# A change to a kernel

A Trainium2 kernel in Tile. Each change is traced through the code before it is run; then its result is given, and at the end why.

## The inputs

From the reference program:

~~~python
D_MODEL = 1024
BATCH = 1
SEQ = 2048
DEPTH = 1
HEAD_DIM = 64
N_ATTN_HEADS = 8
N_HGRN_HEADS = 8
ATTN_WIDTH = N_ATTN_HEADS * HEAD_DIM
HGRN_WIDTH = N_HGRN_HEADS * HEAD_DIM
MIX_WIDTH = ATTN_WIDTH + HGRN_WIDTH
IN_PROJ_WIDTH = 3 * ATTN_WIDTH + 4 * HGRN_WIDTH
DILATED_CONFIGS = ((128, 1), (512, 4), (2048, 16))
ATTN_BLOCK = 128
HGRN_CHUNK = 32
N_GROUPS = 4
EXPERTS_PER_GROUP = 8
N_EXPERTS = N_GROUPS * EXPERTS_PER_GROUP
EXPERT_TOP_K = 2
D_EXPERT = 512
MOE_BLOCK = 128
EPS = 1e-6
kernel_name = "hybrid_dilated_attn_hgrn2_hmoe"
_drawn_inputs = setup_inputs
def setup_inputs(seed: int = 0) -> dict:
    key = jax.random.key(seed)
    ks = jax.random.split(key, 16)
    f32 = jnp.float32
    nrm = lambda k, shape, scale: jax.random.normal(k, shape, f32) * scale
    L = DEPTH
    return {
        "x": jax.random.normal(ks[0], (BATCH, SEQ, D_MODEL), f32),
        "norm1_g": 1.0 + nrm(ks[1], (L, D_MODEL), 0.05),
        "w_in": nrm(ks[2], (L, D_MODEL, IN_PROJ_WIDTH), D_MODEL ** -0.5),
        "attn_norm_g": 1.0 + nrm(ks[3], (L, ATTN_WIDTH), 0.05),
        "hgrn_gamma": nrm(ks[4], (L + 1, HGRN_WIDTH), 0.1),
        "hgrn_norm_g": 1.0 + nrm(ks[5], (L, HGRN_WIDTH), 0.05),
        "w_out": nrm(ks[6], (L, MIX_WIDTH, D_MODEL), MIX_WIDTH ** -0.5),
        "norm2_g": 1.0 + nrm(ks[7], (L, D_MODEL), 0.05),
        "w_group": nrm(ks[8], (L, D_MODEL, N_GROUPS), D_MODEL ** -0.5),
        "b_group": nrm(ks[9], (L, N_GROUPS), 0.01),
        "w_router": nrm(ks[10], (L, D_MODEL, N_EXPERTS), D_MODEL ** -0.5),
        "b_router": nrm(ks[11], (L, N_EXPERTS), 0.01),
        "w_gate": nrm(ks[12], (L, N_EXPERTS, D_MODEL, D_EXPERT), D_MODEL ** -0.5),
        "w_up": nrm(ks[13], (L, N_EXPERTS, D_MODEL, D_EXPERT), D_MODEL ** -0.5),
        "w_down": nrm(ks[14], (L, N_EXPERTS, D_EXPERT, D_MODEL), D_EXPERT ** -0.5),
        "norm_f_g": 1.0 + nrm(ks[15], (D_MODEL,), 0.05),
    }
def setup_inputs(seed=0):
    import zlib
    import numpy as np
    out = dict(_drawn_inputs(seed))
    spreads = {}
    factors = {'hgrn_gamma': 3.522, 'b_group': 5.21, 'b_router': 4.602}
    for name, (base, spread) in spreads.items():
        noise = np.random.default_rng([zlib.crc32(name.encode()), seed]).standard_normal(out[name].shape)
        drawn = base * np.exp(spread * noise) if base else spread * noise
        out[name] = __import__('jax').numpy.asarray(drawn.astype(out[name].dtype))
    for name, factor in factors.items():
        out[name] = (out[name] * factor).astype(out[name].dtype)
    return out
~~~

## The kernel

This version passes the check below. Parts that the changes do not touch are left out, as marked.

~~~python
from contextlib import ExitStack, nullcontext
from itertools import chain
import numpy as np
import concourse.bass as bass
import concourse.tile as tile
from concourse import mybir
from concourse._compat import with_exitstack
F32 = mybir.dt.float32
F32R = mybir.dt.float32r
F16 = mybir.dt.float16
BF16 = mybir.dt.bfloat16
I32 = mybir.dt.int32
U32 = mybir.dt.uint32
AF = mybir.ActivationFunctionType
OP = mybir.AluOpType
AX = mybir.AxisListType
PSUM = bass.MemoryType.PSUM
S = 2048
DM = 1024
NT = S // 128
KT = DM // 128
# ... lines 22 to 34 left out
    same = ch[:, None] == ch[None, :]
# ... lines 36 to 73 left out
NE = 32
FIXED = 1
LATE = 2
PRE = 4
RAW = 6
HS = 11
DS = 8
HD = 14
NEVER = -3.0e38
NL = 40
NB = NE + LATE
RW = "tile"
LAG = 3
AHEAD = 250
YROWS = S + 256
# ... lines 89 to 96 stand in the diff
        want = mean * (len(order) + 1) - total
        r = min(left, key=lambda r: (abs(caps[r] - want), r))
        left.remove(r)
        order.append(r)
        total += caps[r]
    return order + last
class Step:
    def __init__(self, fn, cost, after=(), at=0):
        self.fn, self.cost, self.after, self.at, self.end = fn, cost, list(after), at, None
class Runner:
    def __init__(self):
        self.t = 0.0
    def run(self, streams, until=None):
        while any(streams) if until is None else any(u.end is None for u in until):
            best = None
            for s in streams:
                if not s or any(d.end is None for d, _ in s[0].after):
# ... lines 114 to 118 left out
                if best is None or ready < best[0]:
# ... lines 120 to 136 left out
        with self.tc.high_priority(offset=AHEAD):
            f(self, E)
    return gen if f.__code__.co_flags & 0x20 else plain
class Layer:
    def __init__(self, tc, aps, dbg=None):
        self.tc, self.nc, self.aps, self.dbg = tc, tc.nc, aps, dbg or {}
    def setup(self, ctx):
        tc, nc = self.tc, self.nc
        _, off = shape_tables()
# ... lines 146 to 148 left out
    def load_consts(self, pool, a, b, name):
        _, off = shape_tables()
        t = pool.tile([128, b - a], F32, name=name)
        self.nc.sync.dma_start(t, self.aps['cst'][:, a:b])
        self.c.update({k: t[:, o - a:o - a + w] for k, (o, w) in off.items() if a <= o < b})
    def rsqrt(self, out, ss, n, scale, pool, mul=1.0):
# ... lines 155 to 157 left out
        nc.vector.tensor_scalar(v, ss, scale, EPS, op0=OP.mult, op1=OP.add)
        nc.scalar.activation(y, v, AF.Ln)
        self.root = nc.scalar.activation(y, y, AF.Exp, scale=-0.5).ins
# ... lines 161 to 167 left out
    def x_events(self, xp, sp):
# ... lines 169 to 171 left out
        x2d = self.aps['x'][0]
        _, off = shape_tables()
        X = {}
        def load(n):
            if n < NT:
                xt = X[n] = xp.tile([128, DM], F32, name="xt", bufs=8)
                nc.sync.dma_start(xt, x2d[n * 128:n * 128 + 128])
        def scaled(n):
            xt = X[n]
            ss = sp.tile([128, 1], F32, name="ss")
            junk = xp.tile([128, DM], BF16, name="xjunk", bufs=1)
            with self.tc.issue_after(self.root) if 0 < n < 3 else nullcontext():
                nc.scalar.activation(junk, xt, AF.Square, accum_out=ss)
            rs = sp.tile([128, 1], F32, name="rs")
            self.rsqrt(rs, ss, 1, 1.0 / DM, sp, mul=XSC)
            return rs
        def normed(n):
            nc.vector.tensor_scalar(X[n], X[n], scaled(n), None, op0=OP.mult)
        def step(n):
            if n == 0:
                for i in range(6):
                    load(i)
                for i in range(2):
                    normed(i)
# ... lines 196 to 198 left out
            if n + 2 < NT:
                normed(n + 2)
            for h in range(2):
                pt = self.psum([128, 4, 128], ("S", "hg")[h], (2, 2)[h])
                for k in range(4):
                    kk = 4 * h + k
                    nc.tensor.transpose(pt[:, k, :], X[n][:, kk * 128:(kk + 1) * 128], c['ident'])
                ds = (slice(None), slice(4 * h, 4 * h + 4), slice(n % 4 * 128, n % 4 * 128 + 128))
                xh, xl = self.XH[n // 4][ds], self.XL[n // 4][ds]
                nc.scalar.activation(xh, pt, AF.Copy)
                nc.vector.tensor_sub(xl, pt, xh)
        return [Step(lambda n=n: step(n), 900, at=6500 + 2700 * n) for n in range(NT)]
    def w_raw(self, col, own=True):
        nc = self.nc
        if own and self.rawpool is not None:
            raw = self.rawpool.tile([128, KT, 128], F32, name="wraw0", bufs=3)
            nc.scalar.dma_start(raw, self.aps['w_in'][0, :, col:col + 128].rearrange("(t p) c -> p t c", p=128))
        else:
            raw = self.wpool.tile([128, KT, 128], F32, name="wraw", bufs=2)
            nc.sync.dma_start(raw, self.aps['w_in'][0, :, col:col + 128].rearrange("(t p) c -> p t c", p=128))
# ... lines 219 to 240 left out
        nc.scalar.activation(wh, raw, AF.Copy, scale=sc[:, 0:1])
# ... lines 242 to 256 left out
    def h_weight_steps(self, p, W, first):
# ... lines 258 to 264 left out
        def scale():
# ... lines 266 to 358 left out
    def scores(self, D, B, br, blk):
# ... lines 360 to 363 left out
        W = 128 * nk
# ... lines 365 to 371 left out
        mx = self.asm.tile([128, 2], F32, name="mx")
# ... lines 373 to 379 left out
        nm = orow[:, 128:130]
        nc.vector.tensor_tensor(nm, mx, f[:, 2:4], op=OP.mult)
        halves = self.ap_.tile([128, 1024], F16, name="Ps", bufs=2)[:, 0:4 * W]
        hv = halves.rearrange("p (x h w) -> p x h w", x=2, h=2)
# ... lines 384 to 427 left out
    def combine(self, p, blk, rows, D):
# ... lines 429 to 436 left out
        nm = [t[:, :, 128:130] for t in parts]
        s = [t[:, :, 130:132] for t in parts]
        mn = sm.tile([128, 2, 2], F32, name="mn")
        nc.vector.tensor_tensor(mn, nm[0], nm[1], op=OP.min)
        nc.vector.tensor_tensor(mn, mn, nm[2], op=OP.min)
# ... lines 442 to 481 left out
    def h_tile(self, H, W, n, part):
        nc = self.nc
        q, i = n // 4, n % 4
        if i == 0 and part == 0:
            H['hq', q] = self.hp.tile([128, 4, 512], F32, name="hq", bufs=2)
# ... lines 487 to 498 left out
    def exp_set(self):
        ins = self.nc.scalar.preload_act_table_set('natural_log_exp_and_others')
        self.tc.keep_in_program_order(ins)
        return ins
    def quad_steps(self, p, q, H, ready):
        nc, c, hp = self.nc, self.c, self.hp
        L = {}
        def gates():
# ... lines 507 to 510 left out
            L['key'] = hp.tile([128, 4, 128], F32, name="key", bufs=1)
# ... lines 512 to 552 left out
        def states():
# ... lines 554 to 568 left out
            last = even[:, 0]
            for j in range(1, 9):
# ... lines 571 to 573 left out
                last = d
# ... lines 575 to 594 left out
        def outputs():
# ... lines 596 to 609 left out
            ss = self.asm.tile([128, 8], F32, name="hss")
            nc.vector.tensor_reduce(ss, sq.rearrange("p n (h d) -> p (n h) d", h=2), axis=AX.X, op=OP.add)
            rs = self.asm.tile([128, 8], F32, name="hrs")
# ... lines 613 to 627 left out
    def phase_a(self, ctx, pairs=range(NPAIR)):
# ... lines 629 to 633 left out
        _, off = shape_tables()
        pools, early = ExitStack(), ExitStack()
        def pool(name, bufs=1, stack=pools, **kw):
            return stack.enter_context(tc.tile_pool(name=name, reuse_waits=RW, bufs=bufs, **kw))
        with pools:
# ... lines 639 to 656 left out
            A, F, H, G = [], [], [], []
            D = [dict(vd=vd[p % 2]) for p in range(NPAIR)]
            W = [dict() for p in range(NPAIR)]
            with tc.manual_schedule(engines={mybir.EngineType.PE}):
                p = pairs[0]
                run = Runner()
                with tc.tile_pool(name="xin", reuse_waits=RW, bufs=1) as xp, tc.tile_pool(name="xs", reuse_waits=RW, bufs=2) as sp:
                    self.rawpool = xp
                    X = self.x_events(xp, sp)
# ... lines 666 to 677 left out
                for i, p in enumerate(pairs):
# ... lines 679 to 685 left out
                    last = self.hgrn_steps(p, W[p], h0, F, H)
# ... lines 687 to 698 left out
        for j, nm in ((2, "v"), (0, "q"), (1, "k")):
# ... lines 700 to 763 left out
    def hgrn_steps(self, p, W, w, F, H):
        last, hs = {}, {}
# ... lines 766 to 781 left out
    def b_weights(self, pool, first, free):
        nc, aps = self.nc, self.aps
# ... lines 784 to 788 left out
        def piece(k):
            raw = self.wpool.tile([128, KT, 128], F32, name="wraw", bufs=2).rearrange("p t c -> p (t c)")
            nc.sync.dma_start(raw, aps['w_out'][0, 128 * k:128 * k + 128, :])
# ... lines 792 to 796 left out
        def scale():
# ... lines 798 to 807 left out
        out.append(Step(scale, 110, [(out[-1], 25000)] if first else []))
        return out + [Step(lambda k=k: split(k), 0, free[k // 4]) for k in range(KT)]
    def b_mix(self, t, halves, T, bs, junk):
        nc, m = self.nc, t['m']
        nc.sync.dma_start(t['x'], self.aps['x'][0, t['rows']])
        ss = bs.tile([128, 2], F32, name="bss")
        for i in range(2):
            nc.scalar.activation(junk, m[:, 512 * i:512 * i + 512], AF.Square, accum_out=ss[:, i:i + 1])
        tot = bs.tile([128, 1], F32, name="btot")
        nc.vector.tensor_scalar(tot, ss[:, 1:2], 513.0, None, op0=OP.add)
        sc = bs.tile([128, 2], F32, name="bsc")
        self.power(tot, sc, bs.tile([128, 1], I32, name="we"))
        rs = bs.tile([128, 1], F32, name="brs")
        self.rsqrt(rs, ss[:, 0:1], 1, 1.0 / 512, bs)
        nc.vector.tensor_mul(rs, rs, sc[:, 0:1])
        t['inv'] = bs.tile([128, 1], F32, name="binv")
        nc.vector.tensor_mul(t['inv'], sc[:, 1:2], self.inv)
        for i, f in enumerate((rs, sc[:, 0:1])):
            cs = slice(512 * i, 512 * i + 512)
            nc.scalar.activation(halves[:, cs], m[:, cs], AF.Copy, scale=f)
# ... lines 828 to 831 left out
    def b_first(self, ready):
        self.T = [dict(n=n, rows=slice(128 * n, 128 * n + 128)) for n in range(NT)]
# ... lines 834 to 843 left out
    def b_early(self, ready, mix):
        tc, nc, c, aps = self.tc, self.nc, self.c, self.aps
        self.x2 = tc.dram_tile([YROWS, DM], F32, name="x2d")
        self.h2 = tc.dram_tile([S, DM], F32, name="h2d")
        def pool(name, bufs, **kw):
            return self.bright.enter_context(tc.tile_pool(name=name, reuse_waits=RW, bufs=bufs, side="right", **kw))
# ... lines 850 to 852 left out
        g2 = bp.tile([128, DM], F32, name="g2", bufs=1)
        src = aps['norm2_g'][0]
        nc.sync.dma_start(g2, bass.AP(tensor=src.tensor, offset=src.offset, ap=[[0, 128], [1, DM]]))
        T = self.T
        def router():
# ... lines 858 to 863 left out
            nc.sync.dma_start(wr[:, :, 0:4], aps['w_group'][0].rearrange("(t p) g -> p t g", p=128))
            nc.sync.dma_start(wr[:, :, 8:NL], aps['w_router'][0].rearrange("(t p) g -> p t g", p=128))
            nc.sync.dma_start(gc, aps['norm2_g'][0].rearrange("(t p) -> p t", p=128))
# ... lines 867 to 874 left out
        def load(t):
# ... lines 876 to 878 left out
            x = t['x'] = self.bpool[n % 4 == 3 < n].tile([128, DM], F32, name="xb", bufs=(3, 1)[n % 4 == 3 < n])
# ... lines 880 to 882 left out
        def project(t, h, between=None):
            cs = slice(512 * h, 512 * h + 512)
# ... lines 885 to 897 left out
        def normed(t):
            xt = t['x']
            nc.sync.dma_start(self.x2[t['rows']], xt)
            if t['n'] < 2:
                nc.sync.dma_start(self.x2[S + 128 * t['n']:S + 128 * t['n'] + 128], xt)
            if 'ss2' in t:
                ss2 = square(t, slice(512, DM))
                nc.vector.tensor_add(ss2, ss2, t['ss2'])
            else:
                ss2 = square(t, slice(0, DM))
            rs2 = t['rs2'] = bs.tile([128, 1], F32, name="brs2")
            self.rsqrt(rs2, ss2, 1, 1.0 / DM, bs)
            if t['n'] < HD:
                rx = bs.tile([128, 1], F32, name="brx")
                nc.vector.tensor_scalar(rx, rs2, XSC, None, op0=OP.mult)
                halves = bp.tile([128, 2 * DM], F16, name="hh", bufs=1)
                nc.scalar.activation(halves[:, 0:DM], xt, AF.Copy, scale=rx)
                nc.vector.scalar_tensor_tensor(halves[:, DM:2 * DM], xt, rx, halves[:, 0:DM], op0=OP.mult, op1=OP.subtract)
                t['hh'] = halves
            if t['n'] < NT - 1:
# ... lines 918 to 928 stand in the diff
        def first(n):
            project(T[n], 0)
        def second(n):
            project(T[n], 1)
            normed(T[n])
        def middle(n):
            if n == 1:
                fetch(T[3])
# ... lines 937 to 955 left out
            if n >= 3:
                for _ in range(2):
                    next(self.loads, None)
            if n == NT - 1:
                for _ in self.loads:
                    pass
            if n:
                self.b_hidden(T[n - 1], 1)
        def end():
            t = T[NT - 1]
            def between():
                t['ss2'] = square(t, slice(0, 512))
                self.b_hidden(t, 0)
                self.b_logits(NT - 1)
            with tc.high_priority(offset=AHEAD):
                project(t, 1, between)
                normed(t)
# ... lines 973 to 987 left out
    def b_turn(self, pool, tag, bufs, src, h):
# ... lines 989 to 992 left out
        return pt, slice(4 * h, 4 * h + 4)
    def b_hidden(self, t, h):
# ... lines 995 to 998 left out
        last = h == 1 and t['n'] == NT - 1
        pt, hs = self.b_turn(self.bps[not last], ("ht", "mt")[last], 2 - last, t['x'], h)
        self.nc.scalar.activation(t['hT'][:, hs], pt, AF.Copy)
# ... lines 1002 to 1016 left out
    def b_logits(self, n):
# ... lines 1018 to 1029 left out
        else:
            for k in range(KT):
                nc.tensor.matmul(pl, hT[:, k], self.wr[:, k], start=(k == 0), stop=(k == KT - 1))
            nc.vector.scalar_tensor_tensor(self.LG[:, t['n']], pl, t['rs2'], self.br, op0=OP.mult, op1=OP.add)
        for a, b in ROUTE:
            if b == n:
# ... lines 1036 to 1039 left out
                with self.tc.high_priority(offset=AHEAD):
# ... lines 1041 to 1043 left out
                    if b:
                        self.later.setdefault(b, []).append(lambda g=g: [None for _ in g])
                    else:
                        self.late = g
    def route_tail(self):
        g = self.tail
        next(g)
        for _ in self.late:
            pass
# ... lines 1053 to 1055 left out
    def phase_b(self, ctx):
# ... lines 1057 to 1059 left out
        with ExitStack() as left:
            def pool(name, bufs, **kw):
                return left.enter_context(tc.tile_pool(name=name, reuse_waits=RW, bufs=bufs, **kw))
# ... lines 1063 to 1076 left out
    def route_setup(self, rb, ps):
        nc, rp = self.nc, self.rpool
        _, off = shape_tables()
# ... lines 1080 to 1082 left out
        nc.sync.dma_start(self.gf, bass.AP(tensor=src.tensor, offset=src.offset, ap=[[0, 128], [1, DM]]))
# ... lines 1084 to 1099 left out
        nc.gpsimd.tensor_copy(self.bbefore, self.c['before'])
# ... lines 1101 to 1110 left out
    def route_group(self, t, ps, n0, n1):
# ... lines 1112 to 1131 left out
        nc.vector.tensor_tensor(M[:, :, ns], c['slots'][:, None, None, 0:NE].to_broadcast([128, 2, n, NE]),
                                ei[:, :, 0:2].rearrange("p n k -> p k n")[:, :, :, None].to_broadcast([128, 2, n, NE]),
                                op=OP.is_equal)
# ... lines 1135 to 1160 left out
        A = {}
# ... lines 1162 to 1164 left out
                nc.vector.tensor_scalar(A[i, k], c['slots'], self.pk[:, k, n0 + i:n0 + i + 1], None, op0=OP.is_equal)
# ... lines 1166 to 1191 left out
    def route_end(self, t, ps, gates):
        nc, c, M = self.nc, self.c, self.M
        last = (self.sums[:, NT - 1], M[:, 0, NT - 1], M[:, 1, NT - 1])
# ... lines 1195 to 1217 left out
        L = t.tile([128, 2, 256], F32, name="L")
# ... lines 1219 to 1237 left out
        with ExitStack() as behind:
            for i in self.hold[0:0]:
                behind.enter_context(self.tc.issue_after(i))
            for _ in gates:
                pass
# ... lines 1243 to 1249 left out
    def route_over(self):
# ... lines 1251 to 1259 left out
        nc.vector.tensor_reduce(nov, self.nblk, axis=AX.X, op=OP.add)
        nc.vector.tensor_copy(self.nov, nov[0:1])
    def overflow(self):
        tc, nc = self.tc, self.nc
        some = nc.values_load(self.nov[0:1, 0:1], min_val=0, max_val=NE)
        with tc.If(some > 0):
            with tc.tile_pool(name="ov", reuse_waits=RW, bufs=1) as t:
                for E in self.E[-LATE:]:
# ... lines 1268 to 1271 left out
                with tc.For_i(0, n_ov, 1) as j:
                    with tc.tile_pool(name="ow", reuse_waits=RW, bufs=2) as w, tc.tile_pool(name="op", reuse_waits=RW, bufs=1, space=PSUM) as ps:
                        self.overflow_block(j, ebi, w, ps)
            with tc.tile_pool(name="of", reuse_waits=RW, bufs=2) as t:
                for n in range(NT):
                    x = t.tile([128, DM], F32, name="ofx")
                    nc.sync.dma_start(x, self.x2[128 * n:128 * n + 128])
                    self.normed(x, t, t.tile([128, DM], F32, name="ofj"))
                    nc.sync.dma_start(self.out[128 * n:128 * n + 128], x)
    def overflow_lists(self, t):
# ... lines 1282 to 1296 left out
        nc.vector.tensor_reduce(eb, m1, axis=AX.X, op=OP.add)
# ... lines 1298 to 1310 left out
        cap = t.tile([128, NT], F32, name="ocap")
# ... lines 1312 to 1318 left out
        nc.vector.tensor_reduce(rank, m1, axis=AX.X, op=OP.add)
        rk = t.tile([128, 2, NT], F32, name="ork")
        for k in range(2):
            b3 = lambda a: a[:, None, :].to_broadcast([128, NT, NE])
            nc.vector.tensor_tensor(oh, self.M[:, k], b3(rank), op=OP.mult)
            nc.vector.tensor_reduce(rk[:, k], oh, axis=AX.X, op=OP.add)
            for src, dst in ((rowb, row), (self.capr, cap)):
                nc.vector.tensor_tensor(oh, b3(iota), rk[:, k, :, None].to_broadcast([128, NT, NE]), op=OP.is_equal)
                nc.vector.tensor_tensor(oh, oh, b3(src), op=OP.mult)
                nc.vector.tensor_reduce(dst, oh, axis=AX.X, op=OP.add)
            nc.vector.tensor_add(row, row, self.pk[:, k])
            nc.vector.tensor_tensor(ov, self.pk[:, k], cap, op=OP.is_ge)
# ... lines 1331 to 1336 left out
            for n in range(NT):
                nc.gpsimd.indirect_dma_start(out=self.ovt, in_=data[:, k, n, :], in_offset=None,
                                             out_offset=bass.IndirectOffsetOnAxis(ap=ri[:, k, n:n + 1], axis=0))
        return ebi
    def overflow_block(self, j, ebi, w, ps):
        nc, c, aps = self.nc, self.c, self.aps
        e = nc.sync.value_load(ebi[0:1, bass.ds(j, 1)], min_val=0, max_val=NE - 1)
        li = w.tile([128, 2], F32, name="oli")
        nc.sync.dma_start(li, self.ovt[bass.ds(j * 128, 128), :])
# ... lines 1346 to 1356 left out
        nc.gpsimd.indirect_dma_start(out=xg, out_offset=None, in_=self.h2,
                                     in_offset=bass.IndirectOffsetOnAxis(ap=gi, axis=0))
        def transposed(src, n, nm):
            dst = w.tile([128, n, 128], F32, name=nm)
            for h in range(n // 4):
                pt = ps.tile([128, 4, 128], F32, name="otr", bufs=2)
                for k in range(4):
                    nc.tensor.transpose(pt[:, k, :], src[:, (4 * h + k) * 128:(4 * h + k + 1) * 128], c['ident'])
                nc.scalar.activation(dst[:, 4 * h:4 * h + 4], pt, AF.Copy)
            return dst
        xT = transposed(xg, KT, "oxT")
        acc = []
        for nm in ('w_gate', 'w_up'):
# ... lines 1370 to 1376 stand in the diff
        nc.scalar.activation(hid, acc[0], AF.Silu)
        nc.vector.tensor_mul(hid, acc[1], hid)
        hT = transposed(hid, 4, "ohT")
        yo = w.tile([128, DM], F32, name="oyo")
        for h in range(2):
            p = ps.tile([128, 512], F32, name="oy")
            for f in range(4):
                wt = w.tile([128, 512], F32, name="owt")
                nc.sync.dma_start(wt, aps['w_down'][0][bass.ds(e, 1), 128 * f:128 * f + 128, 512 * h:512 * h + 512]
                                  .rearrange("o p f -> (o p) f"))
                nc.tensor.matmul(p, hT[:, f], wt, start=(f == 0), stop=(f == 3))
            nc.vector.tensor_scalar(yo[:, 512 * h:512 * h + 512], p, li[:, 1:2], None, op0=OP.mult)
        nc.gpsimd.indirect_dma_start(out=self.x2, in_=yo, in_offset=None,
                                     out_offset=bass.IndirectOffsetOnAxis(ap=si, axis=0), compute_op=OP.add)
    def open_experts(self):
        tc = self.tc
        self.ovt = tc.dram_tile([65 * 128, 2], F32, name="ovt")
        self.mw = self.ctx.enter_context(tc.tile_pool(name="mw", reuse_waits=RW, bufs=1, side="right"))
        self.spare = self.mw.tile([128, 1024], BF16, name="eL", bufs=HS)
        self.expert_in(self.E[0])
        self.hold.insert(1, self.nc.cur_bb.bb.instructions[-1])
    def phase_c(self, ctx):
        tc, nc, aps = self.tc, self.nc, self.aps
        with tc.tile_pool(name="mx", reuse_waits=RW, bufs=1, side="right") as self.mx, \
                tc.tile_pool(name="psm", reuse_waits=RW, bufs=1, space=PSUM) as self.psm, \
                tc.tile_pool(name="fs", reuse_waits=RW, bufs=2) as self.fs:
            E = self.E
            with tc.manual_schedule(engines={mybir.EngineType.PE}):
                for x in self.expert_x(E[0]):
                    pass
                self.route_over()
                rest = self.mx.tile([CAPMAX - 128, DM], F32, name="xg1")
# ... lines 1409 to 1412 left out
                out = iter(())
                for r in range(NE):
                    x = self.expert_x(E[r + 1]) if r + 1 < NE else iter(())
                    if r < NE:
                        for _ in self.expert_up(E[r]):
                            next(out, None)
                            next(x, None)
                    for _ in x:
                        pass
                    for _ in out:
                        pass
                    if r + 2 < NE:
                        self.expert_in(E[r + 2])
                    if 0 < r < NE - LATE:
                        for i, _ in enumerate(self.expert_down(E[r - 1])):
                            if i == 2:
                                self.expert_hid(E[r])
                        out = self.expert_out(E[r - 1])
                    if r == NE - LATE:
                        self.late_base()
                        self.weights_down(E[r + 1])
# ... lines 1434 to 1463 stand in the diff
    def preload(self):
        self.E = [dict(r=r, cap=CAPS[r], tails=[(0, 128)] + ([(1, CAPS[r] - 128)] if CAPS[r] > 128 else []))
                  for r in even_order(CAPS)]
        for i in range(FIXED):
            self.E[i]['e'] = i
        self.early = []
        def load():
            for i, src in enumerate(self.up_sources(0)):
                if 4 <= i < 4 + PRE:
                    raw = self.pre.tile([128, 1024], F32, name="pre", bufs=PRE)
                    self.nc.sync.dma_start(raw, src)
                else:
                    raw = self.w_raw_piece(src)
                self.early.append(raw)
                yield
# ... lines 1479 to 1485 stand in the diff
        return [self.aps['w_down'][0][es, 128 * h:128 * h + 128, :].rearrange("o p f -> p (o f)") for h in range(4)]
    def w_raw_piece(self, src):
        raw = self.mraw.tile([128, 1024], F32, name="eraw", bufs=RAW)
        self.nc.sync.dma_start(raw, src)
        return raw
    def w_piece(self, raw):
        nc = self.nc
        H = self.mw.tile([128, 1024], F32R, name="eH", bufs=HS)
        L = self.spare or self.mw.tile([128, 1024], BF16, name="eL", bufs=HS)
        self.spare = None
        nc.scalar.activation(H, raw, AF.Copy)
# ... lines 1497 to 1500 left out
        with self.tc.issue_after(hold) if hold else nullcontext():
            (nc.gpsimd if on_pool else nc.vector).tensor_sub(L, raw, H.bitcast(F32))
        return H, L
    def weights_up(self, E):
# ... lines 1505 to 1508 left out
        W = E['W'] = {}
# ... lines 1510 to 1512 left out
    def weights_down(self, E):
        for h, src in enumerate(self.down_sources(E['e'])):
            w = E['W']['w_down', h] = self.mw.tile([128, 1024], F32, name="eD", bufs=DS)
            self.nc.sync.dma_start(w, src)
    @soon
    def expert_in(self, E):
        nc, r = self.nc, E['r']
        E['xg'] = []
        for i, w in E['tails']:
            if r == 0:
                x = self.mw.tile([128, DM], F32, name="eH", bufs=HS)[0:w]
            else:
                x = self.mx.tile([w, DM], F32, name=f"xg{i}")
            if not any(E is e for e in self.E[0:2]):
                nc.gpsimd.indirect_dma_start(out=x, out_offset=None, in_=self.h2,
                                             in_offset=bass.IndirectOffsetOnAxis(ap=self.sidx[0:w, i, r:r + 1], axis=0),
                                             bounds_check=S - 1, oob_is_err=False)
            else:
                nc.gpsimd.indirect_dma_start(out=x, out_offset=None, in_=self.h2,
                                             in_offset=bass.IndirectOffsetOnAxis(ap=self.gidx[0:w, i, r:r + 1], axis=0))
            E['xg'].append(x)
    @soon
    def expert_x(self, E):
        nc, cap = self.nc, E['cap']
        xs = E['xs'] = self.mx.tile([128, KT, 2, cap], F32R, name="xs", bufs=2)
        xb = E['xb'] = self.mx.tile([128, KT, cap], BF16, name="xb", bufs=2)
        for i, w, k0, n in [(0, 128, 0, 4), (0, 128, 4, 4)] + [(i, w, 0, KT) for i, w in E['tails'][1:]]:
# ... lines 1540 to 1543 left out
            ks, cs = slice(k0, k0 + n), slice(128 * i, 128 * i + w)
            nc.scalar.activation(xs[:, ks, 0, cs], pt, AF.Copy)
            nc.vector.tensor_sub(xs[:, ks, 1, cs], pt, xs[:, ks, 0, cs].bitcast(F32))
            nc.vector.tensor_copy(xb[:, ks, cs], xs[:, ks, 0, cs].bitcast(F32))
            yield
    @soon
    def expert_up(self, E):
        nc, cap, W, xs, xb = self.nc, E['cap'], E['W'], E['xs'], E['xb']
        hs = E['hs'] = self.mx.tile([128, 4, cap], F32, name="hs", bufs=2)
        if cap > 128:
            t = self.mx.tile([128, 4, cap], F32, name="t")
            for j, nm in enumerate(('w_gate', 'w_up')):
                for f2 in range(2):
                    gu = self.psm.tile([128, 2, 512], F32, name="acc", bufs=3)
                    for low in range(2):
                        for i in range(2):
                            for k in range(KT):
# ... lines 1561 to 1570 stand in the diff
                    nc.scalar.activation(s, gu[:, :, cap:2 * cap], AF.Copy)
                    if j == 0:
                        nc.vector.tensor_add(s, gu[:, :, 0:cap], s)
                        nc.scalar.activation(t[:, fs], s, AF.Silu)
                    else:
                        nc.vector.tensor_add(s, gu[:, :, 0:cap], s)
                        nc.vector.tensor_mul(hs[:, fs], s, t[:, fs])
                    yield
            return
        gu = self.psm.tile([128, 2, 512], F32, name="acc", bufs=3)
# ... lines 1581 to 1590 stand in the diff
        nc.scalar.activation(t, gu[:, 0], AF.Silu)
        nc.vector.tensor_mul(t, gu[:, 1], t)
        E['t'] = t
        yield
    @soon
    def expert_hid(self, E):
        nc, cap, hs = self.nc, E['cap'], E['hs']
        if cap > 128:
# ... lines 1599 to 1603 left out
        E['hid'] = nc.scalar.activation(hs, pt, AF.Copy).ins
    @soon
    def expert_down(self, E):
        nc, r, cap, W, hs = self.nc, E['r'], E['cap'], E['W'], E['hs']
        if cap > 128:
            yT = E['yT'] = self.mx.tile([128, KT, cap], F32, name="yT")
            for d2 in range(KT // 2):
                py = self.psm.tile([128, 2, 512], F32, name="acc", bufs=3)
                for j in range(2):
                    for f in range(4):
                        o = 128 * (2 * d2 + j)
                        nc.tensor.matmul(py[:, j, 0:cap], W['w_down', f][:, o:o + 128], hs[:, f], start=(f == 0),
                                         stop=(f == 3))
                nc.scalar.activation(yT[:, 2 * d2:2 * d2 + 2], py[:, :, 0:cap], AF.Copy)
# ... lines 1618 to 1624 stand in the diff
            for f in range(4):
                ds_ = slice(512 * h, 512 * h + 512)
                nc.tensor.matmul(py, hs[:, f], W['w_down', f][:, ds_], start=(f == 0), stop=(f == 3))
                if f == 1:
                    yield
            hs_ = slice(512 * h, 512 * h + 512)
            if E is self.E[-1]:
                x = E['xo'][:, hs_]
                nc.vector.scalar_tensor_tensor(x, py, self.gate[:, 0, r:r + 1], x, op0=OP.mult, op1=OP.add)
            else:
                self.gated(E['yo'][:, hs_], py, self.gate[:, 0, r:r + 1], h)
            yield
    def gated(self, dst, src, g, h):
        if h == 0:
            self.nc.scalar.activation(dst, src, AF.Copy, scale=g)
# ... lines 1640 to 1642 left out
    def expert_out(self, E):
        nc, r, cap = self.nc, E['r'], E['cap']
        for i, w in E['tails']:
            if cap > 128:
                yo = self.mx.tile([w, DM], F32, name=f"yo{i}")
                for h in range(2):
                    pt = self.psm.tile([128, 4, 128], F32, name="tr", bufs=2)
                    for k in range(4):
                        nc.tensor.transpose(pt[0:w, k, :], E['yT'][:, 4 * h + k, 128 * i:128 * i + w], self.c['ident'])
                    self.gated(yo[:, 512 * h:512 * h + 512], pt[0:w].rearrange("p k c -> p (k c)"),
# ... lines 1653 to 1655 left out
            else:
                yo = E['yo']
            nc.gpsimd.indirect_dma_start(out=self.x2, in_=yo, in_offset=None,
                                         out_offset=bass.IndirectOffsetOnAxis(ap=self.sidx[0:w, i, r:r + 1], axis=0),
                                         bounds_check=S - 1, oob_is_err=False, compute_op=OP.add)
            yield
    def late_base(self):
        nc = self.nc
        self.silu = True
        for E, nm in zip(self.E[-LATE:], ("yo1", "xg0")):
            r = E['r']
            x = E['xo'] = self.mx.tile([128, DM], F32, name=nm)
            nc.gpsimd.indirect_dma_start(out=x, out_offset=None, in_=self.x2[0:S],
                                         in_offset=bass.IndirectOffsetOnAxis(ap=self.gidx[:, 0, r:r + 1], axis=0))
        tok = self.fs.tile([128, LATE], F32, name="tok")
        a, b = (E['r'] for E in self.E[-LATE:])
        for i, r in enumerate((a, b)):
            nc.vector.tensor_copy(tok[:, i:i + 1], self.sidx[:, 0, r:r + 1])
        m = self.fs.tile([128, 128], F32, name="tokm")
# ... lines 1675 to 1677 left out
        self.same = self.fs.tile([128, 128], F32, name="same")
        nc.vector.tensor_scalar(self.same, pt[:, 0], tok[:, 0:1], None, op0=OP.is_equal)
    @soon
    def late_shared(self, E):
        nc = self.nc
        A, B = E, self.E[-1]
        acc = self.psm.tile([128, 2, 512], F32, name="acc", bufs=3)
        for h in range(2):
            hs = slice(512 * h, 512 * h + 512)
            nc.tensor.matmul(acc[:, h], self.same, A['yo'][:, hs], start=True, stop=True)
        nc.vector.tensor_add(A['xo'], A['xo'], A['yo'])
# ... lines 1689 to 1695 stand in the diff
    def normed(self, x, pool, junk):
        nc = self.nc
        ss = pool.tile([128, 1], F32, name="fss")
        nc.scalar.activation(junk, x, AF.Square, accum_out=ss)
        rs = pool.tile([128, 1], F32, name="frs")
        self.rsqrt(rs, ss, 1, 1.0 / DM, pool)
        nc.vector.scalar_tensor_tensor(x, x, rs, self.gf, op0=OP.mult, op1=OP.mult)
    def final_load(self, a, b):
        if a == 0:
            self.X = []
# ... lines 1706 to 1732 stand in the diff
        self.ctx, self.out = ctx, out
        self.later, self.pieces, self.hold = {}, 0, []
        self.bright = ExitStack()
        if 'mix' in self.aps:
            self.mix = self.aps['mix']
            with self.tc.manual_schedule(engines={mybir.EngineType.PE}):
                self.xpool = self.bright.enter_context(self.tc.tile_pool(name="xpool", bufs=1, side="right"))
                self.wsm = self.bsm = self.xpool
                with self.tc.tile_pool(name="ps0", bufs=2, space=PSUM) as p0, self.tc.tile_pool(name="wpx", bufs=2, side="right") as self.wpool:
# ... lines 1742 to 1752 left out
def kernel_body(ctx, tc, aps, out):
    L = Layer(tc, aps)
    L.run(ctx, out)
# ... lines 1756 to 1758 left out
def kernel(**inputs):
# ... lines 1760 to 1764 left out
    arrays, aps = {}, {}
    for name in _INS + ['cst']:
        a = np.ascontiguousarray(inputs[name])
        arrays[f"in_{name}_dram"] = a
        aps[name] = nc.dram_tensor(f"in_{name}_dram", a.shape, mybir.dt.from_np(a.dtype), kind="ExternalInput").ap()
    shape, dtype = _OUTS[0]
    out = nc.dram_tensor("out_0_dram", shape, mybir.dt.from_np(np.dtype(dtype)), kind="ExternalOutput").ap()
    with _tile.TileContext(nc) as tc:
        kernel_body(tc, aps, out[0])
    r = _run(nc, [arrays], core_ids=[0])
    return r.results[0]["out_0_dram"]
~~~

## The check

Each version is built for the chip and then run in the instruction-level simulator with its race detector on. The run must end, and the outputs must be finite and agree with the reference within bounds. A version can fail by a data race, a semaphore race, a deadlock, NaN or inf, wrong values, a read of memory that it has not written, or a refusal by the build. The simulator fills memory that was never written with NaN and refuses most reads of bytes that still belong to an earlier tile. Tile gives a tile its slot at its first write; tiles of one tag take their slots in the order in which the code first writes them, while other ready work may be reordered; a deadlock over slots is found when the kernel is built. The race detector takes semaphore waits and drains, with what follows from them, as order. Queue order serves between TensorE's matmuls and transposes, except in the row-tile case below; on another engine it does not order a compute instruction's write after an earlier compute instruction's read, whatever the distance. It also counts as data races, when nothing orders them, two engines on one PSUM bank and 32-partition quadrant, reads included; two matmuls from different row tiles of one tiling mode into one bank and quadrant; and two Pool instructions in which different Q7 cores both read or both write the same 16 partitions, the cores being counted from each operand's start partition. A wait on an engine's compute instruction covers its earlier compute instructions. Most reads of SBUF or PSUM bytes last written under another tensor's name are refused, padding included.

## Change 1, to the kernel above

~~~diff
--- before.py
+++ after.py
@@ -89,8 +89,8 @@
 DIL = {1: 1, 2: 4, 3: 16}
 def even_order(caps):
     left = list(range(FIXED, len(caps)))
-    last = left[-4:]
-    left = left[:-4]
+    last = left[:2] + left[-2:]
+    left = left[2:-2]
     mean = sum(caps) / len(caps)
     order, total = list(range(FIXED)), sum(caps[:FIXED])
     while left:
@@ -918,11 +918,13 @@
                 store(t)
         def store(t):
             h2 = self.bpool[t['n'] % 2 if t['n'] > 1 else 0].tile([128, DM], F32, name="h2", bufs=1)
+            hv = h2.rearrange("p (t c) -> p t c", t=2)
+            x, g = (a.rearrange("p (c t) -> p t c", t=2) for a in (t['x'], g2))
             if t['n'] < NT - 1:
-                nc.vector.scalar_tensor_tensor(h2, t['x'], t['rs2'], g2, op0=OP.mult, op1=OP.mult)
+                nc.vector.scalar_tensor_tensor(hv, x, t['rs2'], g, op0=OP.mult, op1=OP.mult)
             else:
-                nc.scalar.activation(h2, t['x'], AF.Copy, scale=t['rs2'])
-                nc.gpsimd.tensor_tensor(h2, h2, g2, op=OP.mult)
+                nc.scalar.activation(hv, x, AF.Copy, scale=t['rs2'])
+                nc.gpsimd.tensor_tensor(hv, hv, g, op=OP.mult)
             nc.sync.dma_start(self.h2[t['rows']], h2)
         B = [Step(lambda: (fetch(T[1]), fetch(T[2]), load(T[1])), 0, ready[0])]
         B.append(Step(lambda: None, 0, [(mix[-1], 9000)]))
@@ -1370,7 +1372,8 @@
             p = ps.tile([128, 512], F32, name="o" + nm)
             for k in range(KT):
                 wt = w.tile([128, 512], F32, name="owt")
-                nc.sync.dma_start(wt, aps[nm][0][bass.ds(e, 1), 128 * k:128 * k + 128, :].rearrange("o p f -> (o p) f"))
+                a = 256 * (k % 4) + k // 4
+                nc.sync.dma_start(wt, aps[nm][0][bass.ds(e, 1), a:a + 255:2, :].rearrange("o p f -> (o p) f"))
                 nc.tensor.matmul(p, xT[:, k], wt, start=(k == 0), stop=(k == KT - 1))
             acc.append(p)
         hid = w.tile([128, 512], F32, name="ohid")
@@ -1434,30 +1437,32 @@
                         self.final_load(0, 9)
                     if r == 0 or r >= NE - LATE:
                         self.expert_hid(E[r])
-                    if r == NE - 1:
-                        self.final_norm(6, 9)
-                        self.final_store(6, 9)
-                        self.final_load(13, NT)
                     if r >= NE - LATE - 1:
+                        if r < NE - LATE:
+                            for _ in out:
+                                pass
+                            out = iter(())
                         for _ in self.expert_down(E[r]):
                             next(out, None)
                         if r < NE - LATE:
                             out = chain(out, self.expert_out(E[r]))
                     if r == NE - LATE:
                         self.late_shared(E[r])
-                        self.final_norm(0, 3)
-                        self.final_store(0, 3)
-                        self.final_load(9, 11)
-                        self.final_norm(3, 6)
-                        self.final_store(3, 6)
-                        self.final_load(11, 13)
+                        for a in (0, 3, 6):
+                            self.final_norm(a, a + 3)
+                            self.final_store(a, a + 3)
+                        self.final_load(9, 13)
+                        self.final_load(13, NT)
                     if r + 2 < NE:
                         self.weights_up(E[r + 2])
                     if r + 1 < NE - 1:
                         self.weights_down(E[r + 1])
-                for a, b in ((9, 11), (11, 13), (13, 15), (15, 16)):
+                for a, b in ((9, 13), (13, NT)):
                     self.final_norm(a, b)
                     self.final_store(a, b)
+                    if b == 13:
+                        for e in E[-LATE:]:
+                            self.normed(e['xo'], self.fs, self.mw.tile([128, DM], BF16, name="eL", bufs=HS))
                 for e in E[-LATE:]:
                     self.late_out(e)
         self.overflow()
@@ -1479,7 +1484,7 @@
         self.loads = load()
     def up_sources(self, e):
         es = slice(e, e + 1) if isinstance(e, int) else bass.ds(e, 1)
-        return [self.aps[nm][0][es, 256 * h:256 * h + 256, :].rearrange("o (t p) f -> p (o t) f", p=128)
+        return [self.aps[nm][0][es, 256 * h:256 * h + 256, :].rearrange("o (p t) f -> p (o t) f", p=128)
                 for nm in ('w_gate', 'w_up') for h in range(4)]
     def down_sources(self, e):
         es = slice(e, e + 1) if isinstance(e, int) else bass.ds(e, 1)
@@ -1561,10 +1566,10 @@
                                 w = W[nm, k // 2][low]
                                 o = 512 * (k % 2) + 128 * (2 * f2 + i)
                                 if low:
-                                    nc.tensor.matmul(gu[:, i, 0:cap], w[:, o:o + 128], xb[:, k], start=False,
+                                    nc.tensor.matmul(gu[:, i, 0:cap], w[:, o:o + 128], xb[:, 4 * (k % 2) + k // 2], start=False,
                                                      stop=(k == KT - 1), skip_group_check=True)
                                 else:
-                                    nc.tensor.matmul(gu[:, i, 0:2 * cap], w[:, o:o + 128], xs[:, k], start=(k == 0),
+                                    nc.tensor.matmul(gu[:, i, 0:2 * cap], w[:, o:o + 128], xs[:, 4 * (k % 2) + k // 2], start=(k == 0),
                                                      stop=False, skip_group_check=True)
                     s = self.mx.tile([128, 2, cap], F32, name="s", bufs=2)
                     fs = slice(2 * f2, 2 * f2 + 2)
@@ -1581,10 +1586,10 @@
         for j, nm in enumerate(('w_gate', 'w_up')):
             for k in range(KT):
                 H, L = W[nm, k // 2]
-                fs = slice(512 * (k % 2), 512 * (k % 2) + 512)
-                nc.tensor.matmul(gu[:, j], xs[:, k, 0], H[:, fs], start=(k == 0), stop=False)
-                nc.tensor.matmul(gu[:, j], xs[:, k, 1], H[:, fs], start=False, stop=False)
-                nc.tensor.matmul(gu[:, j], xb[:, k], L[:, fs], start=False, stop=(k == KT - 1))
+                fs, x = slice(512 * (k % 2), 512 * (k % 2) + 512), 4 * (k % 2) + k // 2
+                nc.tensor.matmul(gu[:, j], xs[:, x, 0], H[:, fs], start=(k == 0), stop=False)
+                nc.tensor.matmul(gu[:, j], xs[:, x, 1], H[:, fs], start=False, stop=False)
+                nc.tensor.matmul(gu[:, j], xb[:, x], L[:, fs], start=False, stop=(k == KT - 1))
                 if k % 4 == 3 and (j, k) != (1, KT - 1):
                     yield
         t = self.mx.tile([128, 512], F32, name="ts")
@@ -1618,7 +1623,7 @@
                 yield
             return
         if E is not self.E[-1]:
-            E['yo'] = self.mx.tile([128, DM], F32, name="xg1" if E is self.E[-3] else "yo0")
+            E['yo'] = self.mx.tile([128, DM], F32, name="yo0")
         acc = self.psm.tile([128, 2, 512], F32, name="acc", bufs=3)
         for h in range(2):
             py = acc[:, h]
@@ -1689,7 +1694,6 @@
         nc.vector.tensor_add(B['xo'], B['xo'], acc.rearrange("p h c -> p (h c)"))
     def late_out(self, E):
         nc = self.nc
-        self.normed(E['xo'], self.fs, self.mw.tile([128, DM], BF16, name="eL", bufs=HS))
         nc.gpsimd.indirect_dma_start(out=self.out, in_=E['xo'], in_offset=None,
                                      out_offset=bass.IndirectOffsetOnAxis(ap=self.sidx[:, 0, E['r']:E['r'] + 1], axis=0),
                                      bounds_check=S - 1, oob_is_err=False)
@@ -1706,27 +1710,30 @@
         for n in range(a, b):
             if n < RAW or n > 12:
                 x = self.mraw.tile([128, DM], F32, name="eraw", bufs=RAW)
+            elif n < 9:
+                x = self.mw.tile([128, DM], F32, name="eH", bufs=HS)
             else:
-                x = self.mw.tile([128, DM], F32, name="eH", bufs=HS)
-            self.nc.sync.dma_start(x, self.x2[128 * n:128 * n + 128])
+                x = self.mw.tile([128, DM], F32, name="eD", bufs=DS)
+            with self.tc.issue_after(self.stored) if a > 8 else nullcontext():
+                self.nc.sync.dma_start(x, self.x2[128 * n:128 * n + 128])
             self.X.append(x)
     def final_norm(self, a, b):
         nc, n = self.nc, b - a
         junk = self.mw.tile([128, DM], BF16, name="eL", bufs=HS)
-        ss = self.fs.tile([128, n], F32, name="gss")
+        ss = self.fs.tile([128, 4], F32, name="gss")[:, 0:n]
         for i in range(n):
-            with self.tc.issue_after(self.E[-2 if a < 6 else -1]['hid']):
+            with self.tc.issue_after(self.E[-2 if a < 9 else -1]['hid']):
                 nc.scalar.activation(junk, self.X[a + i], AF.Square, accum_out=ss[:, i:i + 1])
-        if a in (0, 6):
+        if a in (0, 9):
             self.exp_set()
-        rs = self.fs.tile([128, n], F32, name="grs")
+        rs = self.fs.tile([128, 4], F32, name="grs")[:, 0:n]
         self.rsqrt(rs, ss, n, 1.0 / DM, self.fs)
         for i in range(n):
             x = self.X[a + i]
             nc.vector.scalar_tensor_tensor(x, x, rs[:, i:i + 1], self.gf, op0=OP.mult, op1=OP.mult)
     def final_store(self, a, b):
         for n in range(a, b):
-            self.nc.sync.dma_start(self.out[128 * n:128 * n + 128], self.X[n])
+            self.stored = self.nc.sync.dma_start(self.out[128 * n:128 * n + 128], self.X[n]).ins
     def run(self, ctx, out):
         self.nc.scalar.preload_act_table_set('natural_log_exp_and_others')
         self.setup(ctx)
~~~

### Trace

1. The hunks, in order.
 - `even_order`: the tail becomes ranks 1, 2, 30, 31 instead of 28 to 31.
 - `store`: the columns of `h2` are permuted through `hv`, `x`, `g`.
 - `overflow_block`: the weight rows are read from `a` with step 2.
 - Main loop: `out` is drained before the down step at r=29. Norms 0 to 8, their stores and loads 9 to 15 all move to r=30. The last groups become (9,13) and (13,16). The late `normed` calls move ahead of the second group.
 - `up_sources`: `(t p)` becomes `(p t)`.
 - Two matmul hunks: `xs`/`xb` are indexed by `4*(k%2)+k//2`.
 - `expert_down`: the `xg1` special case goes.
 - `late_out`: it loses its `normed`.
 - `final_load`, `final_norm`, `final_store`: tag `eD` for n=9..12, `issue_after(self.stored)`, `[128,4]` tiles `gss` and `grs`, new thresholds 9.

2. Column permutation. `hv` maps (t,c) to stored column 512t+c, and `x` maps (t,c) to original column 2c+t. `g2` is taken by the same pattern. Does any reader of `h2` still expect the old order? `expert_in` and `overflow_block` are the printed readers. The router path takes its input from the `halves` of `normed` or from `b_hidden`, both of which read `t['x']`, so it keeps natural order. Every column of the tile is written (2 x 512) before `self.h2[t['rows']]` is stored. VectorE gets SBUF fp32 operands with step 2, ScalarE likewise, and GpSimd works on SBUF only. The Pool multiply writes the same addresses it reads, element for element.

3. Weight match. Piece h, partition p, half t now holds row 256h+2p+t. At k=2h+t the matmul takes x index 4t+h, whose partition p is stored column 512t+128h+p, i.e. c=128h+p, original column 256h+2p+t.
 - k=0: x 0, rows 0,2,...,254.
 - k=3: h=1, t=1, x 5, stored 640+p, original 257+2p, weight row 256+2p+1. Equal.
 - k=7: x 7, stored 896+p, original 769+2p; weight 768+2p+1. Equal.

 Both expert_up branches, `low` and not, use the same index. `start=(k == 0)` and `stop=(k == KT - 1)` still follow k, so each bank's accumulation is unchanged. `W[nm, k // 2]` with offset 512*(k%2) picks piece h, half t.

4. Is all of `xs` written when k=1 reads x 4? `expert_x(E[0])` is drained before the loop, and `for _ in x` drains E[r+1] before the next `expert_up`. Both halves stand earlier in program order, so Tile sees the dependencies.

5. Overflow. For k: stored 128k+p has t=k//4, c=128(k%4)+p, original 256(k%4)+2p+k//4. `a:a+255:2` gives 128 rows. At k=7, a=769, the end is 1024 and the last row is 1023: in bounds. `w_down` contracts over hidden features, which are not permuted.

6. Order of experts. E[28], E[29] are ranks 1 and 2. CAPS is left out, so both cap > 128 and cap = 128 have to be tried. The pair E[-2:] is unchanged, so the late code keeps its ranks.

7. Cap > 128 at r=29. `expert_down(E[28])` writes `yT` (one slot) and `out = expert_out(E[28])` reads it. Without a drain, `expert_down(E[29])` would write `yT` ahead of transposes that still need it, under a manual PE order. Now `for _ in out: pass` issues all those transposes first, and then `out = iter(())`. E[29] gets the slot. `chain(out, self.expert_out(E[r]))` is then drained at r=30 before `late_base`. The `i == 2` call of `expert_hid` is reached, as that branch of `expert_down` has KT//2=4 trips with a yield each.

8. Tags at that turn. `hs` has two slots: hs28 is read by down(28) and hs29 stays until down(29). hs30 is written at r=30 after hs28 is done. `xg1`: E[28]'s tile is read by `expert_x` at r=27 before `expert_in(E[29])` in the same trip. `yo0`: E[29] uses it in `expert_out`, drained before `expert_down(E[30])` asks for it. `yo1`: E[29]'s scatter precedes `late_base`, which takes the tag for `xo`. With cap = 128, down(29) writes `yo0` after E[28]'s scatter has been issued, for the same reason. All of these close on the drains.

9. Does `late_base` see E[29]'s addition? The scatter into `self.x2` stands earlier than the gathers and `final_load(0, 9)`; the DRAM tile's tracked accesses order them. In the main loop no printed expert adds to `x2` after that; late experts go through `xo` and `late_out`.

10. Slots for the final tiles. n=0..5 take six `eraw` slots; all up weights have been loaded through it by then. n=6..8 take `eH`: 11 slots less 8 of E[31] leaves 3. n=9..12 take `eD`: `weights_down(E[31])` was issued at the start of the r=30 tail, holding 4 of 8, and the 4 of E[30] fall free after `expert_down(E[30])`, which stands before. n=13..15 take `eraw` slots of tiles whose stores are already written in the code. The guard `r + 1 < NE - 1` asks for no more `eD` at r=30. Shape and dtype of `eD` are [128,1024] fp32.

11. Can the new edge close a cycle? Load 9 follows store 8 on the sync queue. Store 8 needs norm 6..8, which needs loads 6..8 and `E[-2]['hid']`, set by `expert_hid(E[30])` before. None of these needs loads 9 to 15. E[31]'s weight loads come earlier too: `weights_up(E[31])` at r=29, `weights_down(E[31])` before `final_load(0, 9)`. No cycle. `self.stored` is first assigned by `final_store(0, 3)` before the first load with a > 8.

12. Norms. `final_norm(9,13)` runs after the loop, so `E[-1]['hid']` exists. n=4 fits `[128, 4]`; for n=3 only columns 0:3 are written and read. `gss` grows by four bytes. Junk `eL` tiles: 8 of 11 belong to E[31], three junk tiles fit, and each is released after its squares. `exp_set` at a=0 serves 0 to 8; Silu of E[31] comes between; a=9 sets it again. The left-out part of `rsqrt` allocates from `fs` by n; nothing printed makes 4 special.

13. Late rows. E[-2]'s `xo` is finished in `late_shared`, E[-1]'s in `expert_down(E[31])`; both stand before the moved `normed`. Each is normalised once, since `late_out` lost its call. The scatters to `self.out` still follow all `final_store` calls in the code, so the late rows overwrite the plain ones as the tracked writes of one DRAM tensor.

14. `rearrange("o (p t) f -> p (o t) f", p=128)` gives [128,2,512] as before, with partitions two rows apart; the two rows are adjacent, so runs grow to 4 KiB. Partition stays dim 0 on the SBUF side, which is where the Trainium skill's SBUF page says partitions come from.

15. Weighing. No fault was met. The riskiest new access is the single-slot `yT` write of E[29] after E[28], closed by `for _ in out: pass`; next is `eD` reuse, closed by the count 4+4=8. What remains open is the left-out CAPS and the hidden lines of `expert_hid`. The forecast is that this version passes.

Verdict before the run: it passes the check (chance of passing: 84 in 100).

### Result

The version passed the check.

## Why change 1 passed

A near version deadlocked:

~~~text
DeadlockException: Deadlock detected!
Tile eH_24415 (needed by I-24417, InstActivation from kernel.py::1497) is waiting for a slot of tag 'eH' (without tag= or offset=, a tile's tag is its name) of pool 'mw' (bufs=11); all of that tag's slots are held by eH_24043, eH_24049, eH_24055, eH_24061, eH_24067, eH_24073, eH_24079, eH_24085, eH_24397, eH_24403, eH_24409.
Tile yT_24313 (needed by I-24323, InstActivation from kernel.py::1618) is waiting for a slot of tag 'yT' (without tag= or offset=, a tile's tag is its name) of pool 'mx' (bufs=1); all of that tag's slots are held by yT_24272.
[cut]
~~~

From that version to this one:

~~~diff
--- before.py
+++ after.py
@@ -1439,4 +1439,8 @@
                         self.expert_hid(E[r])
                     if r >= NE - LATE - 1:
+                        if r < NE - LATE:
+                            for _ in out:
+                                pass
+                            out = iter(())
                         for _ in self.expert_down(E[r]):
                             next(out, None)
~~~

The easiest place to break was the one-slot `yT` at r=29. `even_order` now puts ranks 1 and 2 at E[28] and E[29]. The near version's message shows `yT` tiles there, a tag that only the `cap > 128` branch uses.

At r=29 `expert_down(E[28])` fills `yT`, and `out = self.expert_out(E[28])` is a generator whose transposes are not yet issued. Without the new lines, `expert_down(E[29])` reaches its first `nc.scalar.activation(yT[...], py, ...)` before its first yield, so before any `next(out, None)`. The slot's readers then stand behind that expert's matmuls in the manual TensorE order. Those matmuls can stall in turn: the loop takes four `py` tiles from the three `acc` slots, and the first is freed only by the activation that waits for `yT`. That this closes the cycle is likely; the left-out lines of `expert_out` decide how many readers stand behind the fourth.

The message fits: `yT_24313` waits while `yT_24272` holds the only slot (bufs=1). These are likely E[29]'s and E[28]'s tiles. The wait of `eH_24415`, a piece of a later `weights_up`, with all 11 slots held, is likely a consequence of the stall.

In the passing version `for _ in out: pass` issues every read of E[28]'s `yT` first, and `out = iter(())` leaves nothing to interleave.

The deciding rule, from the code and the message: when a tag has one slot and the old tile's readers are on an engine with manual order, no reader may stand there behind work that waits for the next tile's first write; issuing every reader first is the safe way.

On a chip. No chip run of this version is shown, and a pass in the simulator leaves that open.

The trace in hindsight. Step 7 decided it: it named the second `yT` under manual TensorE order and closed it with the drain. Step 1 is false in "Norms 0 to 8, their stores and loads 9 to 15 all move to r=30": norms and stores 0 to 5 and loads 9 to 12 already stood there; only norms and stores 6 to 8 and loads 13 to 15 moved from r=31. No verdict hung on it. The message settles step 6's open case: `yT` is in use for two successive tiles, so the wide branch runs. Step 12 rested on the left-out part of `rsqrt`, and the pass settles that doubt for the check.

To carry over. When a reordering of work brings a wider case to a hand-scheduled turn, check each one-slot tag: draining the generator that holds the old tile's reads before the next tile's first write is the safe way; interleaved after it, no read may stand in the manual order behind work that waits for that write.
